# Placement of the sparse softmax exponentials in the scalar engine's second mixer pass

A Trainium2 kernel in raw Bass, reviewed for correctness before it was run.

## The reference

~~~python
import jax, jax.numpy as jnp
from jax import lax
import numpy as np
D_MODEL = 1024
BATCH = 1
SEQ = 1024
DEPTH = 1
RET_HEADS = 4
RET_DK = 128
RET_DV = 256
RET_CHUNK = 128
RET_QK = RET_HEADS * RET_DK
RET_V = RET_HEADS * RET_DV
ROPE_BASE = 10000.0
CONV_WIDTH = 1024
CONV_K = 3
IN_SPLITS = (RET_QK, RET_QK, RET_V, RET_V, CONV_WIDTH, CONV_WIDTH, CONV_WIDTH, D_MODEL, D_MODEL)
IN_WIDTH = 2 * RET_QK + 2 * RET_V + 3 * CONV_WIDTH + 2 * D_MODEL
PEER_HEADS = 8
PEER_NKEYS = 128
PEER_NEXPERTS = PEER_NKEYS * PEER_NKEYS
PEER_QDIM = 256
PEER_HALF = PEER_QDIM // 2
PEER_TOPK = 16
PEER_TOK_BLOCK = 128
PLE_DIM = 256
EPS = 1e-6
kernel_name = "hybrid_retention_shortconv_peer_block"
def rms_norm(x, g):
    xf = x.astype(jnp.float32)
    y = xf * lax.rsqrt(jnp.mean(xf * xf, axis=-1, keepdims=True) + EPS)
    return (y * g.astype(jnp.float32)).astype(x.dtype)
def rotary(x):
    s, half = x.shape[1], x.shape[-1] // 2
    inv = ROPE_BASE ** (-jnp.arange(half, dtype=jnp.float32) / half)
    ang = jnp.arange(s, dtype=jnp.float32)[:, None] * inv[None, :]
    cos = jnp.cos(ang)[None, :, None, :]
    sin = jnp.sin(ang)[None, :, None, :]
    x1, x2 = x[..., :half], x[..., half:]
    out = jnp.concatenate([x1 * cos - x2 * sin, x1 * sin + x2 * cos], axis=-1)
    return out.astype(x.dtype)
def chunkwise_retention(q, k, v):
    b, s, h, dk = q.shape
    dv = v.shape[-1]
    c = RET_CHUNK
    n = s // c
    log_gamma = jnp.log1p(-(2.0 ** (-5.0 - jnp.arange(h, dtype=jnp.float32))))
    pos = jnp.arange(c, dtype=jnp.float32)
    diff = pos[:, None] - pos[None, :]
    causal = diff >= 0
    decay = jnp.where(causal[None], jnp.exp(log_gamma[:, None, None] * jnp.where(causal, diff, 0.0)[None]), 0.0)
    xi = jnp.exp(log_gamma[:, None] * (pos[None, :] + 1.0))
    zeta = jnp.exp(log_gamma[:, None] * (c - 1.0 - pos[None, :]))
    chunk_decay = jnp.exp(log_gamma * c)
    qc = q.reshape(b, n, c, h, dk)
    kc = k.reshape(b, n, c, h, dk)
    vc = v.reshape(b, n, c, h, dv)
    scores = jnp.einsum('bnihd,bnjhd->bnhij', qc, kc).astype(jnp.float32) * decay[None, None]
    intra = jnp.einsum('bnhij,bnjhe->bnihe', scores, vc.astype(jnp.float32))
    kv = jnp.einsum('bnjhd,hj,bnjhe->bnhde', kc.astype(jnp.float32), zeta, vc.astype(jnp.float32))
    def step(state, kv_n):
        return state * chunk_decay[None, :, None, None] + kv_n, state
    init = jnp.zeros((b, h, dk, dv), jnp.float32)
    _, prev = lax.scan(step, init, jnp.moveaxis(kv, 1, 0))
    prev = jnp.moveaxis(prev, 0, 1)
    cross = jnp.einsum('bnihd,hi,bnhde->bnihe', qc.astype(jnp.float32), xi, prev)
    return (intra + cross).reshape(b, s, h, dv)
def head_group_norm(y):
    mu = jnp.mean(y, axis=-1, keepdims=True)
    yc = y - mu
    return yc * lax.rsqrt(jnp.mean(yc * yc, axis=-1, keepdims=True) + EPS)
def causal_short_conv(z, w, bias):
    width = z.shape[-1]
    y = lax.conv_general_dilated(z, w[:, None, :].astype(z.dtype), window_strides=(1,),
                                 padding=[(CONV_K - 1, 0)],
                                 dimension_numbers=('NWC', 'WIO', 'NWC'),
                                 feature_group_count=width)
    return y + bias.astype(z.dtype)
def peer_ffn(a, w_q, k1, k2, u, v):
    b, s, d = a.shape
    t = b * s
    af = a.reshape(t, d)
    q = (af @ w_q).reshape(t, PEER_HEADS, 2, PEER_HALF)
    s1 = jnp.einsum('thd,hnd->thn', q[:, :, 0], k1).astype(jnp.float32)
    s2 = jnp.einsum('thd,hnd->thn', q[:, :, 1], k2).astype(jnp.float32)
    v1, i1 = lax.top_k(s1, PEER_TOPK)
    v2, i2 = lax.top_k(s2, PEER_TOPK)
    cand_s = (v1[..., :, None] + v2[..., None, :]).reshape(t, PEER_HEADS, PEER_TOPK * PEER_TOPK)
    cand_i = (i1[..., :, None] * PEER_NKEYS + i2[..., None, :]).reshape(t, PEER_HEADS, PEER_TOPK * PEER_TOPK)
    top_s, top_pos = lax.top_k(cand_s, PEER_TOPK)
    idx = jnp.take_along_axis(cand_i, top_pos, axis=-1)
    gate = jax.nn.softmax(top_s, axis=-1)
    n_sel = PEER_HEADS * PEER_TOPK
    nb = t // PEER_TOK_BLOCK
    idx = idx.reshape(nb, PEER_TOK_BLOCK, n_sel)
    gate = gate.reshape(nb, PEER_TOK_BLOCK, n_sel)
    xb_all = af.reshape(nb, PEER_TOK_BLOCK, d)
    def block(args):
        xb, ib, gb = args
        ue = jnp.take(u, ib, axis=0)
        act = jax.nn.gelu(jnp.einsum('td,ted->te', xb, ue).astype(jnp.float32), approximate=False)
        ve = jnp.take(v, ib, axis=0)
        return jnp.einsum('te,ted->td', (gb * act).astype(xb.dtype), ve)
    out = lax.map(block, (xb_all, idx, gate))
    return out.reshape(b, s, d)
def setup_inputs(seed: int = 0) -> dict:
    key = jax.random.key(seed)
    ks = jax.random.split(key, 24)
    f32 = jnp.float32
    nrm = lambda k, shape, scale: jax.random.normal(k, shape, f32) * scale
    return {
        "x": nrm(ks[0], (BATCH, SEQ, D_MODEL), 1.0),
        "p": nrm(ks[1], (DEPTH, BATCH, SEQ, PLE_DIM), 1.0),
        "g_mix": 1.0 + nrm(ks[2], (DEPTH, D_MODEL), 0.01),
        "w_in": nrm(ks[3], (DEPTH, D_MODEL, IN_WIDTH), D_MODEL ** -0.5),
        "conv_w": nrm(ks[4], (DEPTH, CONV_K, CONV_WIDTH), CONV_K ** -0.5),
        "conv_b": nrm(ks[5], (DEPTH, CONV_WIDTH), 0.01),
        "w_ret_up": nrm(ks[6], (DEPTH, RET_V, D_MODEL), RET_V ** -0.5),
        "w_conv_up": nrm(ks[7], (DEPTH, CONV_WIDTH, D_MODEL), CONV_WIDTH ** -0.5),
        "w_out": nrm(ks[8], (DEPTH, D_MODEL, D_MODEL), D_MODEL ** -0.5),
        "g_ffn": 1.0 + nrm(ks[9], (DEPTH, D_MODEL), 0.01),
        "w_peer_q": nrm(ks[10], (DEPTH, D_MODEL, PEER_HEADS * PEER_QDIM), D_MODEL ** -0.5),
        "peer_k1": nrm(ks[11], (DEPTH, PEER_HEADS, PEER_NKEYS, PEER_HALF), PEER_HALF ** -0.5),
        "peer_k2": nrm(ks[12], (DEPTH, PEER_HEADS, PEER_NKEYS, PEER_HALF), PEER_HALF ** -0.5),
        "peer_u": nrm(ks[13], (DEPTH, PEER_NEXPERTS, D_MODEL), D_MODEL ** -0.5),
        "peer_v": nrm(ks[14], (DEPTH, PEER_NEXPERTS, D_MODEL), 0.5),
        "g_ple": 1.0 + nrm(ks[15], (DEPTH, D_MODEL), 0.01),
        "w_ple_proj": nrm(ks[16], (DEPTH, PLE_DIM, D_MODEL), PLE_DIM ** -0.5),
        "w_ple_gate": nrm(ks[17], (DEPTH, D_MODEL, D_MODEL), D_MODEL ** -0.5),
        "g_final": 1.0 + nrm(ks[18], (D_MODEL,), 0.01),
    }
def reference(x, p, g_mix, w_in, conv_w, conv_b, w_ret_up, w_conv_up, w_out, g_ffn,
              w_peer_q, peer_k1, peer_k2, peer_u, peer_v, g_ple, w_ple_proj, w_ple_gate, g_final):
    b, s, d = x.shape
    offsets = np.cumsum(IN_SPLITS)[:-1].tolist()
    h = x
    for i in range(DEPTH):
        a = rms_norm(h, g_mix[i])
        proj = a @ w_in[i]
        q, k, v, g_ret, cb, cc, ch, gate_r, gate_c = jnp.split(proj, offsets, axis=-1)
        q = rotary(q.reshape(b, s, RET_HEADS, RET_DK))
        k = rotary(k.reshape(b, s, RET_HEADS, RET_DK)) * (RET_DK ** -0.5)
        v = v.reshape(b, s, RET_HEADS, RET_DV)
        ret = head_group_norm(chunkwise_retention(q, k, v)).reshape(b, s, RET_V)
        ret = (jax.nn.silu(g_ret.astype(jnp.float32)) * ret).astype(x.dtype)
        y_ret = ret @ w_ret_up[i]
        z = causal_short_conv(cc * ch, conv_w[i], conv_b[i])
        y_conv = (cb * z) @ w_conv_up[i]
        merged = jax.nn.sigmoid(gate_r) * y_ret + jax.nn.sigmoid(gate_c) * y_conv
        h = h + merged @ w_out[i]
        h = h + peer_ffn(rms_norm(h, g_ffn[i]), w_peer_q[i], peer_k1[i], peer_k2[i], peer_u[i], peer_v[i])
        ple = p[i] @ w_ple_proj[i]
        h = h + jax.nn.sigmoid(rms_norm(h, g_ple[i]) @ w_ple_gate[i]) * ple
    return rms_norm(h, g_final)
_drawn_inputs = setup_inputs
def setup_inputs(seed=0):
    import zlib
    import numpy as np
    out = dict(_drawn_inputs(seed))
    spreads = {}
    factors = {'conv_b': 3.753, 'g_ffn': 2.716, 'g_ple': 8.0, 'g_final': 5.812}
    for name, (base, spread) in spreads.items():
        noise = np.random.default_rng([zlib.crc32(name.encode()), seed]).standard_normal(out[name].shape)
        drawn = base * np.exp(spread * noise) if base else spread * noise
        out[name] = __import__('jax').numpy.asarray(drawn.astype(out[name].dtype))
    for name, factor in factors.items():
        out[name] = (out[name] * factor).astype(out[name].dtype)
    return out
~~~

## The kernel before

This version deadlocked:

~~~text
DeadlockException: Deadlock detected!
simulate(): machine quiescent with 20 timeline(s) still parked — deadlock:
  core 0 I-12755: parked on SemWait { wait: SyncWait { sync_type: semaphore, id: 165, ant_name: Some("tops_ready"), wait_mode: sem_ge_imm, wait_value: Some(1), wait_reg: None }, receive_overhead_ns: 8 }
  core 0 I-12757: parked on DeviceAcquire { device: Engine { engine: Activation, component: WAIT_STAGE }, role: OTHER, parts: DeviceParts { mask: 65535, mode: 0 } }
  core 0 I-12759: parked on DeviceAcquire { device: Engine { engine: Activation, component: WAIT_STAGE }, role: OTHER, parts: DeviceParts { mask: 65535, mode: 0 } }
  core 0 I-12761: parked on DeviceAcquire { device: Engine { engine: Activation, component: WAIT_STAGE }, role: OTHER, parts: DeviceParts { mask: 65535, mode: 0 } }
  core 0 I-17718: parked on SemWait { wait: SyncWait { sync_type: semaphore, id: 105, ant_name: Some("main_drained0"), wait_mode: sem_ge_imm, wait_value: Some(66), wait_reg: None }, receive_overhead_ns: 11 }
  core 0 I-22867: parked on SemWait { wait: SyncWait { sync_type: semaphore, id: 103, ant_name: Some("tile_split"), wait_mode: sem_ge_reg, wait_value: None, wait_reg: Some("SP_tmp_244") }, receive_overhead_ns: 0 }
  core 0 I-658: parked on SemWait { wait: SyncWait { sync_type: semaphore, id: 102, ant_name: Some("hi_made"), wait_mode: sem_ge_imm, wait_value: Some(131), wait_reg: None }, receive_overhead_ns: 35 }
[cut]
~~~

Parts that the change does not touch are left out, as marked.

~~~python
import collections
from contextlib import ExitStack
import numpy as np
import concourse.bass as bass
from concourse import mybir
F32 = mybir.dt.float32
F32R = mybir.dt.float32r
BF16 = mybir.dt.bfloat16
U32 = mybir.dt.uint32
ALU = mybir.AluOpType
ACT = mybir.ActivationFunctionType
AX_X = mybir.AxisListType.X
P = 128
D = 1024
T = 1024
DC = D // P
HALF = 512
HEADS, DK, DV = 4, 128, 256
CHUNK = 128
NCH = T // CHUNK
PH, NKEYS, TOPK = 8, 128, 16
TT = T // P
PLE = 256
EPS = 1e-6
LOWEST = -3.0e38
NE = NKEYS
R_PAIR = 0
M1_PAIR = R_PAIR + 3 * HEADS
C_PAIR = M1_PAIR + DC
M2_PAIR = C_PAIR + 3 * DC // 2
O_PAIR = M2_PAIR + DC
Q_PAIR = O_PAIR + DC // 2
S1 = Q_PAIR + PH
A_PAIR = 2 * S1
B_PAIR = A_PAIR + NE // 2
P_PAIR = B_PAIR + NE // 2
F_PAIR = P_PAIR + 1
PAIRS = F_PAIR + DC // 2 - S1
P_TILE = 2 * B_PAIR
F_TILE = P_TILE + 2
P_MAIN = B_PAIR
F_MAIN = P_MAIN + DC // 2
NS = 3
TS = NS * P
TDN = T - TS
ND = TT - NS
HD = TDN // 2
TB = 32
NBLK = TDN // TB
EG = 4
NGRP = NE // EG
LEAD = 16
SPAN = 18
UDOTS = NS * P
DOTS = 2 * UDOTS
WIDTH = (TS, TDN)
START = (0, TS)
CHUNKS = (TS // CHUNK, TDN // CHUNK)
FULL = ((0, 0, HALF), (HALF, HALF, HALF))
PARTS = (((0, 0, TS),), ((0, 0, HD), (HALF, HD, HD)))
DENSE = PARTS[1]
PICKED_AT = 41
ACT_CASTS = 2 * (S1 + M1_PAIR) + 2
STAT_TURN = 2
TURN_AT = 22
NORM_TURN = 5
ACC = (0, 1, 0)
LAST_ROWS = 2 * S1 + NE - 8
SHIFT_ROWS = 2 * S1 + NE - 24
# ... lines 70 to 72 left out
A_DOTS = due(LAST_ROWS)
RING = tuple(range(8))
RING_END = (3, 4, 5, 6, 7)
RING_B = (3, 4, 5, 7, 8, 9, 10, 11, 12)
# ... lines 77 to 89 left out
HOMES, BEFORE, TURN = row_homes()
LAST_LOW = max(k for k in range(DOTS) if HOMES[k] < 3)
FIRST_HEAD = [("kT", 1), ("scores", 0), ("v0", 0), ("v1", 1), ("kv", 0)]
HEAD = [("o0", 0), ("o1", 1), ("mean", 0), ("kT", 1), ("scores", 0), ("var", 1), ("v0", 0), ("v1", 1), ("kv", 0)]
LAST = [("o0", 0), ("o1", 1), ("mean", 0), ("var", 1)]
# ... lines 95 to 108 left out
SCRATCH_R = (3 + 5 * (HEADS - 1) + 2, 2 + 4 * (HEADS - 1) + 2)
FILLED_R = sum(SCRATCH_R)
# ... lines 111 to 138 left out
def build(nc, x_t, p_t, stream, u_rows, v_rows, key_t, gains, conv_c, rope, head_c, shape_c, out_t,
          score_d, act_d, gate_d, res_d):
    with ExitStack() as ctx:
        def sem(name):
            return ctx.enter_context(nc.semaphore(name))
        def psum(name):
            return ctx.enter_context(nc.psum_tensor(name, [P, 2 * HALF], F32))
        base = (nc.sbuf_base + 31) // 32 * 32
        def region(start):
            at = [start]
# ... lines 149 to 154 left out
        K4 = 4096
        set1 = base
        set2 = set1 + 16 * K4
        res0 = set2 + 16 * K4
# ... lines 159 to 169 left out
        headz = lay("headz", [P, 2], F32)
        s_idx = lay("s_idx", [P, NS, P], U32)
        lay = region(ring0)
        raw = lay("raw", [P, 2, D], F32)
# ... lines 174 to 226 left out
        conv_end = lay("conv_end", [P, DC, 2], F32)
        s_top = lay("s_top", [P, NS, PH, TOPK], F32)
        lay = region(set2 + 48 * 1024)
        atok = [lay(f"atok{t}", [P, D], F32) for t in range(2)]
        s_ix = lay("s_ix", [P, NS, PH, 3 * TOPK], U32)
        lay = region(set2 + 61 * 1024)
        s_gate = lay("s_gate", [P, NS, P], F32)
        s_dot = lay("s_dot", [P, NS, P], F32)
        lay = region(set2 + 30 * 1024)
        keys0 = lay("keys0", [P, 2 * PH, NKEYS], F32)
# ... lines 237 to 242 left out
        lay = region(set1 + 40 * 1024)
        sc = lay("sc", [P, NS, 2 * PH, NKEYS], F32)
        lay = region(set1 + 40 * 1024)
        s_eq = lay("s_eq", [P, PH * TOPK, TOPK], BF16)
# ... lines 247 to 348 left out
        atok_in = sem("atok_in")
        tops_ready = sem("tops_ready")
        exp_done = sem("exp_done")
        picked_ready = sem("picked_ready")
        idx_ready = sem("idx_ready")
# ... lines 354 to 437 left out
        def _(pool):
# ... lines 439 to 457 left out
            def gather():
# ... lines 459 to 461 left out
                if k == 0:
                    pool.wait_ge(idx_ready, NS)
                    pool.wait_ge(atok_in, 2)
                if k == A_DOTS:
# ... lines 466 to 519 left out
        def _(pe):
# ... lines 521 to 628 left out
            def mixers(ps):
                base, at = S1 * ps, PARTS[ps]
                head(0, ps, True)
                if ps == 0:
# ... lines 633 to 648 left out
                def of_mix(pair, s, **more):
                    tile_mm(2 * pair + s, pair, s, mix_hi[ps], mix_lo[ps], parts=at, **more)
                of_a(base + M1_PAIR, 0, amid=variance)
                of_mix(base + M1_PAIR, 1, ready=2 * DC * ps)
                with pe.Fori(1, DC) as n:
                    of_a(base + M1_PAIR + n, 0)
                    of_mix(base + M1_PAIR + n, 1)
                with pe.Fori(0, DC // 2) as i:
                    for k in range(6):
                        of_a(base + C_PAIR + 3 * i + k // 2, k % 2)
                of_a(base + M2_PAIR, 0)
                pe.wait_ge(z_used, DC * ps + DC + 1)
                of_mix(base + M2_PAIR, 1)
                with pe.Fori(1, DC) as n:
                    of_a(base + M2_PAIR + n, 0)
                    of_mix(base + M2_PAIR + n, 1)
                with pe.Fori(0, DC // 2) as i:
                    for s in range(2):
                        of_a(base + O_PAIR + i, s, ready=2 * DC * ps + DC if s == 0 else None)
            pe.wait_ge(ones_set, 3)
            norm_mean(0, 0, 0)
# ... lines 670 to 681 left out
            pe.wait_ge(keys_in, 16)
            pe.wait_ge(atok_saved, NS)
            queries(0, 0, True)
            for h in range(1, STAT_TURN + 1):
# ... lines 686 to 759 left out
                last.then_inc(s_turned, 1)
            pe.wait_ge(s_out, 2)
            turn_back(0, 1, out0)
            for b in range(TURN_AT, TURN_AT + 2):
                group(b, b % 2)
            turn_back(1, 1, rows[13])
            with pe.Fori((TURN_AT + 2) // 2, NGRP // 2 - 1) as i:
                for u in range(2):
                    group(2 * i + u, u)
            group(NGRP - 2, 0)
            turn_back(2, 0, rows[9])
            group(NGRP - 1, 1)
            pe.wait_ge(b_drained, DC * NGRP + 2)
            def ple_part(n):
                s = n % 2
                if n % 4 == 0:
                    pe.wait_ge(tile_split, P_TILE + n // 4 + 1)
                    pe.wait_ge(row_lo, 4 * DC + 2)
                pe.wait_ge(main_drained[s], P_MAIN + n // 2 + 1)
                for c in range(2):
                    col = (n % 4 * 2 + c) * P
                    for wt, pt in ((w_hi, p_hi), (w_hi, p_lo), (w_lo, p_hi)):
                        for half in range(2):
                            last = pe.matmul(main[s][:, half * HALF:(half + 1) * HALF],
                                             wt[:, n // 4, col:col + P], pt[:, c, half * HALF:(half + 1) * HALF],
                                             start=(c == 0 and wt is w_hi and pt is p_hi),
                                             stop=(c == 1 and wt is w_lo))
                last.then_inc(tile_done if n % 4 == 3 else ple_filled, 1)
            ple_part(0)
            ple_part(1)
            pe.wait_ge(s_added, NS)
            norm_mean(4, 2, 0)
            for n in range(2, DC):
                ple_part(n)
            with pe.Fori(0, DC // 2) as i:
                for s in range(2):
                    tile_mm(F_TILE + 2 * i + s, F_MAIN + i, s, b_hi, b_lo, norm=4 if s == 0 else None)
            norm_mean(5, 2, 0)
        @block.scalar
        def _(act):
            def square(norm, c, ps, src):
                i = DC * norm + c
                if i > 1:
                    act.wait_ge(sq_added, i - 1)
                act.activation(sqb[ps][:, c % 2, :], src, ACT.Square).then_inc(sq_done, 1)
            def rough_rstd(ps, slot, done, count):
                act.activation(nt0[ps][:, :], slot[:, 0:(TS, TDN, T)[ps]], ACT.Ln, bias=eps_t[:, 0:1]).then_inc(done, 1)
                act.wait_ge(done, count + 1)
                act.activation(nt0[ps][:, :], nt0[ps][:, :], ACT.Exp, scale=-0.5).then_inc(done, 1)
            def norm_std(norm, ps, slot):
                act.wait_ge(stat_filled, norm + 1)
                rough_rstd(ps, scr[slot], std_done, 2 * norm)
            def hi_rows(dst, norm, ps):
                for c in range(DC):
                    act.wait_ge(row_made, norm * DC + c + 1)
                    act.copy(dst[:, c, :], rowb[ps][:, c % 4, :]).then_inc(row_hi, 1)
            def high_half(tile, pair, s):
                act.wait_ge(raw_in[s], 16 * pair + 16)
                act.wait_ge(tile_done, tile - 1)
                act.copy(w_hi[:, s, :], raw[:, s, :]).then_inc(hi_made, 1)
            def after(pair, s):
                high_half(2 * pair + s + 2, pair + 1, s)
            act.sem_inc(act_st[0], 16)
            act.sem_inc(act_st[1], 16)
            act.sem_inc(gate_st[0], 16)
            act.sem_inc(gate_st[1], 16)
            act.sem_inc(score_st[0], 16)
            act.sem_inc(score_st[1], 16)
            def load_head(hc):
                act.dma_start(headc[:, :], hc[:, 0:2 * CHUNK]).then_inc(headc_in, 16)
                act.dma_start(headz[:, :], hc[:, 2 * CHUNK:2 * CHUNK + 2]).then_inc(headc_in, 16)
            act.wait_ge(ones_set, 3)
            for c in range(DC):
                act.wait_ge(x_in[0][c], 16)
                square(0, c, 0, res_row(c, 0))
            load_head(head_c[0])
            norm_std(0, 0, 0)
            hi_rows(a_hi[0], 0, 0)
            def ret_hi(cs, ps):
                for c in cs:
                    act.wait_ge(ret_ready, 8 * ps + 2 * (c // 2) + 3)
                    act.copy(mix_hi[ps][:, c, :], res_row(c, ps)).then_inc(row_hi, 1)
            def head(h, ps, first=False, last=False):
                m = retention_scratch(h, ps)
                tile, heads, w = 2 * S1 * ps + 6 * h, HEADS * ps + h, WIDTH[ps]
                if not first:
                    for e in range(2):
                        act.wait_ge(scr_filled, m.filled(f"o{e}"))
                        act.wait_ge(ret_ready, 2 * heads - 1)
                        act.copy(y[ps][:, e, :], scr[e][:, 0:w]).then_inc(scr_drained[e], 1)
                if last:
                    ret_hi(range(0, 3), ps)
                if not last:
                    if not first:
                        act.wait_ge(states_ready, heads)
                        load_head(head_c[bass.ds(h, 1)].rearrange("a p n -> p (a n)"))
                    act.wait_ge(tile_done, tile + 3)
                    act.copy(alike(vrow[ps][:, :], ps), cols(main[0], ps)).then_inc(main_drained[0], 1)
                if not first:
                    for e in range(2):
                        act.wait_ge(centered, 2 * heads - 1 + e)
                        act.activation(sqb[ps][:, e, :], y[ps][:, e, :], ACT.Square).then_inc(ysq_ready, 1)
                if last:
                    ret_hi(range(3, 4), ps)
                if not last:
                    act.wait_ge(scr_filled, m.filled("kT"))
                    act.wait_ge(headc_in, 32 * heads + 32)
                    act.activation(ktok[ps][:, :, :].rearrange("p n k -> p (n k)"), scr[1][:, 0:w], ACT.Copy,
                                   scale=headz[:, 0:1]).then_inc(scr_drained[1], 1)
                if not first:
                    act.wait_ge(scr_filled, m.filled("var"))
                    rough_rstd(ps, scr[1], gstd_done, 2 * (heads - 1))
                if not last:
                    act.wait_ge(scr_filled, m.filled("v0"))
                    act.copy(vtok[ps][:, :, 0:P], scr[0][:, 0:w].rearrange("p (n k) -> p n k", n=CHUNKS[ps])) \
                        .then_inc(scr_drained[0], 1)
                    act.wait_ge(tile_done, tile + 4)
                    act.copy(alike(vrow[ps][:, :], ps), cols(main[1], ps)).then_inc(main_drained[1], 1)
                    act.wait_ge(tile_done, tile + 5)
                    if not first:
                        act.wait_ge(ret_ready, 2 * heads + 1)
                    act.activation(alike(g[ps][:, 0, :], ps), cols(main[0], ps), ACT.Sigmoid).then_inc(sig_ready, 1)
                    act.wait_ge(scr_filled, m.filled("v1"))
                    act.copy(vtok[ps][:, :, P:DV], scr[1][:, 0:w].rearrange("p (n k) -> p n k", n=CHUNKS[ps])) \
                        .then_inc(scr_drained[1], 1)
                    act.wait_ge(tile_done, tile + 6)
                    act.activation(alike(g[ps][:, 1, :], ps), cols(main[1], ps), ACT.Sigmoid).then_inc(sig_ready, 1)
            def mixers(ps, after_heads):
                base = S1 * ps
                head(0, ps, first=True)
                if ps == 0:
                    with act.Fori(1, HEADS) as h:
                        head(h, ps)
                else:
                    for h in range(1, HEADS):
                        head(h, ps)
                head(HEADS, ps, last=True)
                ret_hi(range(4, DC), ps)
                after_heads()
                def gate(tile, merged):
                    act.wait_ge(tile_done, tile + 1)
                    act.wait_ge(merged_done, merged)
                    act.activation(alike(sg[ps][:, :], ps), cols(main[0], ps), ACT.Sigmoid) \
                        .then_inc(main_drained[0], 1)
                done = 3 * DC * ps
                with act.Fori(0, DC) as n:
                    gate(2 * (base + M1_PAIR + n), done + n + 1)
                    if ps:
                        for s in range(2):
                            after(base + M1_PAIR + n, s)
                with act.Fori(0, DC // 2) as i:
                    for k in range(2):
                        pair = base + C_PAIR + 3 * i + (3 * k) // 2
                        act.wait_ge(tile_done, 2 * pair + k + 1)
                        act.wait_ge(merged_done, done + DC + 2 * i + k + 1)
                        act.copy(alike(sg[ps][:, :], ps), cols(main[k], ps)).then_inc(main_drained[k], 1)
                        if ps:
                            for tile in range(3 * k, 3 * k + 3):
                                after(base + C_PAIR + 3 * i + tile // 2, tile % 2)
                        act.wait_ge(z_ready, DC * ps + 2 * i + k + 1)
                        act.copy(row_of(mix_hi[ps], 2 * i + k), z[ps][:, :]).then_inc(z_hi, 1)
                with act.Fori(0, DC) as n:
                    gate(2 * (base + M2_PAIR + n), done + 2 * DC + n + 1)
                    if ps:
                        for s in range(2):
                            after(base + M2_PAIR + n, s)
                for c in range(DC):
                    act.wait_ge(merged_done, done + 2 * DC + c + 2)
                    act.copy(a_hi[ps][:, c, :], res_row(c, ps)).then_inc(row_hi, 1)
                for c in range(DC):
                    act.wait_ge(row_lo, 2 * DC * ps + DC + c + 1)
                    act.dma_start(res_row(c, ps), x_t[c * P:(c + 1) * P, START[ps]:START[ps] + WIDTH[ps]]) \
                        .then_inc(x_in[ps][c], 16)
                norm = 1 + 2 * ps
                with act.Fori(0, DC // 2) as i:
                    for s in range(2):
                        if ps:
                            after(base + O_PAIR + i, s)
                        act.wait_ge(main_drained[s], base + O_PAIR + i + 2)
                        act.wait_ge(sq_added, DC * norm + 2 * i + s - 1)
                        act.activation(sqb[ps][:, s, :], res_row(2 * i + s, ps), ACT.Square).then_inc(sq_done, 1)
                norm_std(norm, ps, 1)
                act.dma_start(keys[ps][:, :, :], key_t).then_inc(keys_in, 16)
                hi_rows(mix_hi[ps], norm, ps)
            def query(h, s, ps):
                act.wait_ge(tile_done, 2 * (S1 * ps + Q_PAIR + h) + s + 1)
                act.copy(alike(qrow[ps][:, s, :], ps), cols(main[s], ps)).then_inc(main_drained[s], 1)
                if ps:
                    after(S1 + Q_PAIR + h, s)
            mixers(0, lambda: None)
            kept = res_d.rearrange("p (c t) -> p c t", c=DC)
            for cs in (slice(0, 2), slice(2, DC)):
                act.dma_start(kept[:, cs, :], res[:, cs, 0:TS]).then_inc(res_st[cs.start // 2], 16)
            act.wait_ge(row_turned, DC)
            for t, slot in ((2, main[0]), (0, scr[0]), (1, scr[1])):
                act.copy(atok[t][:, :], slot[:, :]).then_inc(atok_saved, 1)
            act.wait_ge(res_st[0], 16)
            def scores_in(h, s):
                m = query_scratch(h, 0)
                act.wait_ge(scr_filled, m.filled(f"s{s}"))
                act.copy(sc[:, :, 2 * h + s, :], scr[1][:, 0:TS].rearrange("p (t n) -> p t n", t=NS)) \
                    .then_inc(sc_in, 1)
                act.wait_ge(sc_in, 2 * h + s + 1)
                act.sem_inc(scr_drained[1], 1)
            query(0, 0, 0)
            query(0, 1, 0)
            scores_in(0, 0)
            for q in norm_lo:
                act.wait_ge(q, 8)
            for h in range(1, PH):
                if h <= STAT_TURN:
                    for c in range(DC // STAT_TURN * (h - 1), DC // STAT_TURN * h):
                        act.wait_ge(x_in[1][c], 16)
                        square(2, c, 1, res_row(c, 1))
                query(h, 0, 0)
                scores_in(h - 1, 1)
                query(h, 1, 0)
                scores_in(h, 0)
                if h == STAT_TURN + 1:
                    act.wait_ge(states_ready, HEADS)
                    load_head(head_c[0])
                    norm_std(2, 1, 0)
                if h > STAT_TURN + 1:
                    for c in range(4 * (h - STAT_TURN - 2), min(DC, 4 * (h - STAT_TURN - 1))):
                        act.wait_ge(row_made, 2 * DC + c + 1)
                        act.copy(a_hi[1][:, c, :], rowb[1][:, c % 4, :]).then_inc(row_hi, 1)
            scores_in(PH - 1, 1)
            def tokens_up():
                m = retention_scratch(HEADS, 1)
                act.wait_ge(scr_drained[0], m.drained("mean"))
                act.wait_ge(scr_drained[1], m.drained("var"))
                act.copy(scr[1][:, :], atok[0][:, :]).then_inc(atok_in, 1)
                act.copy(scr[0][:, :], atok[1][:, :]).then_inc(atok_in, 1)
                for t in range(NS):
                    act.wait_ge(tops_ready, t + 1)
                    act.activation(s_top[:, t, :, :], s_top[:, t, :, :], ACT.Exp).then_inc(exp_done, 1)
            mixers(1, tokens_up)
            def scores_out(h, s):
                m = query_scratch(h, 1)
                act.wait_ge(scr_filled, m.filled(f"s{s}"))
                act.wait_ge(score_st[s], 16 * h + 16)
                act.copy(stage[:, s, :], scr[1][:, 0:TDN]).then_inc(scr_drained[1], 1)
                act.wait_ge(scr_drained[1], m.drained(f"s{s}"))
                act.dma_start(score_d[:, :, bass.ds(2 * h + s, 1), :].rearrange("t p a n -> p t (a n)"),
                              stage[:, s, :].rearrange("p (t n) -> p t n", t=ND)).then_inc(score_st[s], 16)
            query(0, 0, 1)
            query(0, 1, 1)
            scores_out(0, 0)
            with act.Fori(1, PH) as h:
                query(h, 0, 1)
                scores_out(h - 1, 1)
                query(h, 1, 1)
                scores_out(h, 0)
            scores_out(PH - 1, 1)
            def softmax(n, values):
                act.wait_ge(tops_ready, n + 1)
                act.activation(values[:, :, :], values[:, :, :], ACT.Exp).then_inc(exp_done, 1)
            def load_scores(j):
                act.dma_start(scores[:, :, :], score_d[j].rearrange("p h n -> p h n")).then_inc(score_in, 16)
            for s in range(2):
                act.wait_ge(score_st[s], 16 * PH + 16)
            load_scores(0)
            def gelu(e):
                s = e % 2
                act.wait_ge(tile_done, 2 * A_PAIR + e + 1)
                act.wait_ge(act_st[s], 16 * (e // 2) + 16)
                act.activation(actb[:, s, :].rearrange("p (a t) -> p a t", a=2),
                               main[s][:, :].rearrange("p (a t) -> p a t", a=2)[:, :, 0:HD], ACT.Gelu) \
                    .then_inc(main_drained[s], 1)
                act.wait_ge(main_drained[s], A_PAIR + e // 2 + 2)
                act.dma_start(act_d[e], actb[:, s, :]).then_inc(act_st[s], 16)
            def weigh_hots(m):
                j, q = divmod(m, 16)
                for w in range(2):
                    act.wait_ge(hot_made, 2 * m + w + 1)
                    for k in range(4):
                        col = 8 * q + 4 * w + k
                        ins = act.activation(oh[:, 4 * w + k, :], hot[:, 4 * w + k, 0:P], ACT.Copy,
                                             scale=packed[j % 2][:, 2, col:col + 1])
                    ins.then_inc(oh_act, 1)
            def gates_out(m):
                block = m // 4
                buf = gbuf[block % 2]
                if m % 4 == 0:
                    act.wait_ge(gate_st[block % 2], 16 * (block // 2) + 16)
                for w in range(2):
                    at = 8 * (m % 4) + 4 * w
                    act.wait_ge(gates_filled, 2 * m + w + 3)
                    act.copy(buf[:, :, at:at + 4].rearrange("p e t -> p t e"),
                             scr[1][:, w * HALF:(w + 1) * HALF].rearrange("p (t e) -> p t e", t=4)) \
                        .then_inc(gates_drained, 1)
                if m % 4 == 3:
                    act.wait_ge(gates_drained, 2 * m + 4)
                    act.dma_start(gate_d[block].rearrange("p e t -> p (e t)"),
                                  buf[:, :, :].rearrange("p e t -> p (e t)")).then_inc(gate_st[block % 2], 16)
            def sparse_gelu(t):
                act.wait_ge(dot_done, P * (t + 1))
                act.activation(s_dot[:, t, :], s_dot[:, t, :], ACT.Gelu).then_inc(s_gelu, 1)
            def load_act(b, k):
                u = b % 2
                act.dma_start(h32[u][:, k, :], act_d[EG * b + k]).then_inc(act_in[k], 16)
            def load_gates(b, dst):
                act.dma_start(dst[:, :, :, :].rearrange("p b e t -> p b (e t)"),
                              gate_d[:, :, EG * b:EG * (b + 1), :].rearrange("b p e t -> p b (e t)")) \
                    .then_inc(gate_ins, 16)
            def v_cast(n):
                b, k = divmod(n, EG)
                act.wait_ge(raw_in[n % 2], 16 * (B_PAIR + n // 2) + 16)
                act.copy(v_hi[b % 2][:, k, :], raw[:, n % 2, :]).then_inc(v_hi_made, 1)
            def h_cast(b, k):
                act.wait_ge(h32_ready, EG * b + k + 1)
                act.copy(h_hi[b % 2][:, k, :], h32[b % 2][:, k, :]).then_inc(hhi_ready, 1)
            swap_at = min(m for m in range(16 * ND) if due(2 * S1 + tile_of(m) - 1) > 2 * P)
            for e in range(NE):
                if e == 0:
                    sparse_gelu(0)
                gelu(e)
                if e + 2 < NE:
                    after(A_PAIR + e // 2, e % 2)
                j, k = divmod(e - LEAD, SPAN)
                if e == LEAD - 1:
                    softmax(NS, sel_v)
                    load_scores(1)
                if 0 <= j < ND:
                    if 1 <= k <= 16:
                        gates_out(16 * j + k - 1)
                    if k < 16:
                        weigh_hots(16 * j + k)
                        if 16 * j + k == swap_at:
                            act.wait_ge(dot_done, 2 * P)
                            act.copy(scr[0][:, :], atok[2][:, :]).then_inc(atok_in, 1)
                            sparse_gelu(1)
                    if k == SPAN - 1 and j + 1 < ND:
                        softmax(NS + j + 1, sel_v)
                        if j + 2 < ND:
                            load_scores(j + 2)
                if e == LEAD + SPAN * ND + 4:
                    sparse_gelu(2)
                if e == NE - 5:
                    act.wait_ge(dot_done, LAST_LOW + 1)
                    for k in range(EG):
                        load_act(0, k)
                if e == NE - 4:
                    for i, q in enumerate(gate_st):
                        act.wait_ge(q, 16 + 16 * ((NBLK + 1 - i) // 2))
                    load_gates(0, gate_first)
                if e == NE - 2:
                    v_cast(0)
            for k in range(EG):
                h_cast(0, k)
            act.wait_ge(tile_done, 2 * B_PAIR)
            load_gates(1, gate_in)
            act.wait_ge(dot_done, A_DOTS)
            for k in range(EG):
                load_act(1, k)
            act.wait_ge(gates_drained, 32 * ND + 2)
            act.dma_start(res[:, :, 0:TS], kept).then_inc(res_in, 16)
            v_cast(1)
            v_cast(2)
            v_cast(3)
            for b in range(NGRP - 1):
                act.wait_ge(b_filled, DC * b + 8)
                if b == 5:
                    act.wait_ge(dot_done, UDOTS + P)
                    act.copy(out0[:, :], scr[0][:, :]).then_inc(s_out, 1)
                if b == TURN_AT - 1:
                    act.wait_ge(dot_done, UDOTS + 2 * P)
                    act.copy(rows[13][:, :], scr[1][:, :]).then_inc(s_out, 1)
                if b:
                    for k in range(EG):
                        load_act(b + 1, k)
                for k in range(EG):
                    v_cast(EG * (b + 1) + k)
                    h_cast(b + 1, k)
                if b + 2 < NGRP:
                    load_gates(b + 2, gate_in)
            act.wait_ge(dot_done, DOTS)
            act.copy(rows[9][:, :], scr[0][:, :]).then_inc(s_out, 1)
            for c in range(2):
                act.dma_start(p_raw[:, c, :], p_t[c * P:(c + 1) * P, :]).then_inc(p_in[c], 16)
            act.wait_ge(b_filled, DC * (NGRP - 1) + 8)
# ... lines 1141 to 1143 left out
            def ple_out(n):
# ... lines 1145 to 1149 left out
                act.copy(ple[:, n, :], main[s][:, :]).then_inc(main_drained[s], 1)
            act.wait_ge(s_added, NS)
            for c in range(DC):
                act.wait_ge(b_drained, DC * (NGRP - 1) + c + 3)
# ... lines 1154 to 1175 left out
        def _(dve):
# ... lines 1177 to 1265 left out
            def rank_sparse(n):
                h, t = divmod(n, NS)
                dve.wait_ge(sc_in, 2 * h + 2)
                return rank((sc[:, t, 2 * h, :], sc[:, t, 2 * h + 1, :]), s_v16, s_left, s_cand, s_candl,
                            lambda a, at: s_ix[:, t, h, a * TOPK + at:a * TOPK + at + 8],
                            lambda at: s_top[:, t, h, at:at + 8])
            def sparse_parts():
                for n in range(NS * PH):
                    yield from rank_sparse(n)
                    yield
# ... lines 1276 to 1279 left out
            def pick_begin(values, sums):
                settled()
                steps.then(dve.tensor_copy(sums[:, :], values[:, :, 0:1].rearrange("p h a -> p (h a)")))
                steps.then(dve.tensor_tensor(values, values, sums[:, :].unsqueeze(2).to_broadcast([P, PH, TOPK]),
                                             ALU.subtract))
                dve.sem_inc(tops_ready, 1)
            def pick_places(ix, at):
                settled()
# ... lines 1288 to 1305 left out
            def pick_end(n, values, sums, dst):
                dve.wait_ge(exp_done, n + 1)
                settled()
                steps.then(dve.tensor_reduce(sums[:, :], values, AX_X, ALU.add))
# ... lines 1310 to 1312 left out
            def pick_sparse(t, key):
# ... lines 1314 to 1320 left out
                steps.mark(dve.scalar_tensor_tensor(s_idx[:, t, :], s_picked[:, 0, :], float(NKEYS), s_picked[:, 1, :],
                                                    ALU.mult, ALU.add))
                pick_end(t, s_top[:, t, :, :], s_gsum, s_gate[:, t, :])
                settled()
                dve.sem_inc(idx_ready, 1)
# ... lines 1326 to 1454 left out
            def mixers(ps, spare):
                base = S1 * ps
                dve.wait_ge(rope_in[ps], 32)
                head(0, ps, first=True)
# ... lines 1459 to 1469 left out
                def gated(n):
                    pair = base + M1_PAIR + n
                    dve.wait_ge(main_drained[0], pair + 2)
                    dve.wait_ge(tile_done, 2 * pair + 2)
# ... lines 1474 to 1476 left out
                    dve.sem_inc(merged_done, 1)
                    spare(2 * (M1_PAIR + n) + 1)
                def conv(i):
                    for k in range(2):
                        tiles = [3 * k, 3 * k + 1, 3 * k + 2]
                        s_ch, s_cb = tiles[1] % 2, tiles[2] % 2
                        pairs = [base + C_PAIR + 3 * i + t // 2 for t in tiles]
                        pair_ch, pair_cb = pairs[1], pairs[2]
                        j = 2 * i + k
# ... lines 1486 to 1514 left out
                def merge(n):
                    pair = base + M2_PAIR + n
                    r = res_row(n, ps)
                    dve.wait_ge(main_drained[0], pair + 2)
# ... lines 1519 to 1526 left out
                def add_out(i):
                    norm = 1 + 2 * ps
                    for s in range(2):
                        r = res_row(2 * i + s, ps)
                        at = DC * norm + 2 * i + s
                        dve.wait_ge(tile_done, 2 * (base + O_PAIR + i) + s + 1)
                        dve.tensor_tensor(alike(r, ps), cols(main[s], ps), alike(r, ps), ALU.add) \
                            .then_inc(main_drained[s], 1)
# ... lines 1535 to 1552 left out
                else:
                    for n in range(DC):
                        gated(n)
                        if n < 2:
                            rank_some(10 if n == 0 else 8 * NS * PH)
                        if n == 1:
                            for t in range(NS):
                                pick_begin(s_top[:, t, :, :], s_gsum)
                        if 2 <= n:
                            pick_sparse(*divmod(n - 2, 2))
                    for i in range(DC // 2):
                        conv(i)
                    for n in range(DC - 1):
                        merge(n)
                dve.wait_ge(tile_done, 2 * (base + M2_PAIR + DC - 1) + 1)
                lo_of(ps, 2 * DC, a_lo[ps], a_hi[ps], range(DC - 1))
                merge(DC - 1)
# ... lines 1570 to 1626 left out
            for j in range(ND + 1):
# ... lines 1628 to 1648 left out
                if j < ND:
                    pick(NS + j)
            dot(A_DOTS - at_dot[0])
            weigh_sparse(2)
# ... lines 1653 to 1743 left out
def kernel(x, p, g_mix, w_in, conv_w, conv_b, w_ret_up, w_conv_up, w_out, g_ffn, w_peer_q, peer_k1,
# ... lines 1745 to 1783 left out
    ins = [nc.dram_tensor(k, v.shape, F32, kind="ExternalInput").ap() for k, v in arrays.items()]
    out_t = nc.dram_tensor("out_t", (D, T), F32, kind="ExternalOutput").ap()
    score_d = nc.dram_tensor("score_d", (ND, P, 2 * PH, NKEYS), F32, kind="Internal").ap()
    act_d = nc.dram_tensor("act_d", (NE, P, TDN), F32, kind="Internal").ap()
    gate_d = nc.dram_tensor("gate_d", (NBLK, P, NKEYS, TB), F32, kind="Internal").ap()
    res_d = nc.dram_tensor("res_d", (P, DC * TS), F32, kind="Internal").ap()
# ... lines 1790 to 1793 left out
~~~

## The change

The second pass finishes ranking and picks the sparse tokens' experts on the vector engine in the gaps of its first merge loop. The scalar engine must supply the exponentials of the top scores to that pick. This version takes the three exponentials out of `tokens_up` and puts them inside the second pass's gate loop, after the third gate. That loop is unrolled in Python for the second pass, and the first pass keeps its hardware loop.

~~~diff
--- before.py
+++ after.py
@@ -901,13 +901,20 @@
                     act.wait_ge(merged_done, merged)
                     act.activation(alike(sg[ps][:, :], ps), cols(main[0], ps), ACT.Sigmoid) \
                         .then_inc(main_drained[0], 1)
                 done = 3 * DC * ps
-                with act.Fori(0, DC) as n:
-                    gate(2 * (base + M1_PAIR + n), done + n + 1)
-                    if ps:
+                if ps == 0:
+                    with act.Fori(0, DC) as n:
+                        gate(2 * (base + M1_PAIR + n), done + n + 1)
+                else:
+                    for n in range(DC):
+                        gate(2 * (base + M1_PAIR + n), done + n + 1)
                         for s in range(2):
                             after(base + M1_PAIR + n, s)
+                        if n == 2:
+                            for t in range(NS):
+                                act.wait_ge(tops_ready, t + 1)
+                                act.activation(s_top[:, t, :, :], s_top[:, t, :, :], ACT.Exp).then_inc(exp_done, 1)
                 with act.Fori(0, DC // 2) as i:
                     for k in range(2):
                         pair = base + C_PAIR + 3 * i + (3 * k) // 2
                         act.wait_ge(tile_done, 2 * pair + k + 1)
@@ -989,11 +996,8 @@
                 act.wait_ge(scr_drained[0], m.drained("mean"))
                 act.wait_ge(scr_drained[1], m.drained("var"))
                 act.copy(scr[1][:, :], atok[0][:, :]).then_inc(atok_in, 1)
                 act.copy(scr[0][:, :], atok[1][:, :]).then_inc(atok_in, 1)
-                for t in range(NS):
-                    act.wait_ge(tops_ready, t + 1)
-                    act.activation(s_top[:, t, :, :], s_top[:, t, :, :], ACT.Exp).then_inc(exp_done, 1)
             mixers(1, tokens_up)
             def scores_out(h, s):
                 m = query_scratch(h, 1)
                 act.wait_ge(scr_filled, m.filled(f"s{s}"))
~~~

## The check

The check is the build for the chip, then a run in the instruction-level simulator with its race detector on. The run must end, and the outputs must be finite and agree with the reference within bounds. The ways it can end:

A. it passes
B. a data race: two accesses to the same memory (SBUF, PSUM or DRAM) that nothing orders, a PSUM bank conflict among them
C. a semaphore race: a wait that different increments can meet, or an increment or clear that is not ordered with a wait and can change what the wait sees
D. deadlock or hang: instructions wait on each other for ever, whether the build finds the cycle, the simulator stops, or the run times out
E. NaN or inf turns up in an output or on the way
F. wrong values: finite, but they differ from the reference by more than the check allows
G. a read of memory that was never written or still holds another tile's data, or an access out of bounds
H. the build refuses the kernel: no space, an operand or instruction that the hardware rules do not allow, or a check of the builder such as low-precision accumulation
I. the chip stops the program with an error

## The review, before the run

**Old cycle.** The scalar engine sat in `tokens_up` on `tops_ready >= 1`. The vector engine posts `tops_ready` only in `pick_begin`, after `gated(1)`. `gated(0)` waits `main_drained[0] >= pair + 2`, with pair = S1 + M1_PAIR = 52 + 12 = 64. That is 66, the value in the deadlock report. The increment comes from the gate that stood behind the exponentials.

**New order, scalar side.** The sequence is gate(0), two `after`, gate(1), two `after`, gate(2), two `after`, then three waits on `tops_ready`.
- gate(2) needs `merged_done >= 24 + 3 = 27`. gate(0) of the first pass waits for 1, so there is one initial credit. The first pass adds 24 and `gated(0)`, `gated(1)` add two, which makes 27.
- `after(66, 1)` is `high_half(135, 67, 1)` and needs `tile_done >= 134`, so tile 133 must finish. Its bank `main[1]` is freed by `gated(1)`. Tile 132 needs `main[0]`, freed around gate(1).
- None of these waits depends on `gated(2)` or later.

**New order, vector side.** `gated(1)` is followed by `rank_some(8 * NS * PH)` and three `pick_begin` calls, which raise `tops_ready` to 3. Ranking needs only `sc_in`, complete since the first pass's queries. The first `exp_done` wait should be in `pick_sparse(0, 1)` at n = 3, after `gated(3)`. `gated(3)` needs gate(3), which follows the exponentials, and these need only the counts already posted. If `pick_end` were reached at n = 2 it would still be safe, because gate(2) and the exponentials do not wait for that pick. The cycle is closed.

**Counts.** `tops_ready` and `exp_done` each get three increments here. `softmax(NS, sel_v)` later waits for 4, and `pick_end(n)` waits for n + 1. Moving the block leaves the numbering intact. In the first pass the `if ps == 0` branch is the old loop body.

**Data on `s_top`.** The vector engine writes it in ranking and in the subtraction. `pick_begin` calls `settled()` and passes each operation through `steps.then` before `dve.sem_inc(tops_ready, 1)`. The scalar engine rewrites it in place with `.then_inc(exp_done, 1)`. The vector engine reads it after `dve.wait_ge(exp_done, n + 1)`. Both directions are ordered, provided `steps.then` waits for its operation, as its use suggests.

**`sc` and `s_eq` overlay.** Both start at `set1 + 40 * 1024`. `sc` is 24 KiB and `s_eq` 4 KiB. All ranking ends at n = 1 and the picks begin at n = 2 on the same engine, so the overlay is safe with the visible `settled()` calls.

**Gathers.** `gather` at k = 0 waits `idx_ready >= 3` and `atok_in >= 2`. The token copies stay in `tokens_up`, ahead of the gates, and the old run got past them. The third `idx_ready` comes after `gated(7)`, which calls `spare(39)`. `PICKED_AT = 41` is just past that, so GpSimd should not block on the indices while splitting tiles the gate loop still needs.

**PSUM.** `scr[1]` and `scr[0]` carry `atok[0]` and `atok[1]` from `tokens_up`. The exponentials touch only SBUF. `main` and `scr` are separate tensors, so the moved block adds no bank conflict.

**Unrolling.** The loop variable becomes an integer, so waits become immediates. Register arithmetic and shapes do not matter here.

**Numerics.** The exponentials still act on scores with the maximum subtracted, once per token tile.

**Least trusted.** The place is what follows the gate loop: the interleave of `gather`, `dot` and `due` with the tile splits, and the reuse of `scr[1]` for norm 3 and the second pass's scores while tile 0's 128 dots must be finished. The old run stopped before any of it, and the relevant waits are in omitted lines. A second hang or a race there would show only now. The visible constants (`PICKED_AT`, `swap_at`, the `dot_done` waits) agree with one another, and nothing visible contradicts them.

Chances: A 58, B 9, C 2, D 16, E 2, F 8, G 3, H 1, I 1.

Forecast: A.

## The result

The version failed with a semaphore race.

~~~text
SemaphoreRace: Activation (I-12759) increments semaphore 102:hi_made from 130 to 131 and is not ordered after Pool (I-656)'s wait for it >= 130, which can be met by Pool (I-654) (incremented it to 130) and also by this update: on hardware the wait may pass after either.
~~~

## The repair

A later version passed the same check. Against the failing version:

~~~diff
--- before.py
+++ after.py
@@ -902,18 +902,20 @@
                     act.activation(alike(sg[ps][:, :], ps), cols(main[0], ps), ACT.Sigmoid) \
                         .then_inc(main_drained[0], 1)
                 done = 3 * DC * ps
                 if ps == 0:
                     with act.Fori(0, DC) as n:
                         gate(2 * (base + M1_PAIR + n), done + n + 1)
                 else:
                     for n in range(DC):
                         gate(2 * (base + M1_PAIR + n), done + n + 1)
+                        if n == 0:
+                            act.wait_ge(tile_split, ACT_CASTS)
                         for s in range(2):
                             after(base + M1_PAIR + n, s)
                         if n == 2:
                             for t in range(NS):
                                 act.wait_ge(tops_ready, t + 1)
                                 act.activation(s_top[:, t, :, :], s_top[:, t, :, :], ACT.Exp).then_inc(exp_done, 1)
                 with act.Fori(0, DC // 2) as i:
                     for k in range(2):
                         pair = base + C_PAIR + 3 * i + (3 * k) // 2
~~~

## Why

**Who raises `hi_made`.** Each high half of a weight tile adds one. `high_half` on the scalar engine ends in `.then_inc(hi_made, 1)`. The message indicates that Pool makes high halves too, since Pool I-654 took the count to 130. Two engines therefore feed one counter, one after the other.

**Where the work changes hands.** S1 = 52 and M1_PAIR = 12, so `ACT_CASTS = 2 * (S1 + M1_PAIR) + 2` is 130. `after(pair, s)` calls `high_half(2 * pair + s + 2, pair + 1, s)`. The first such call in the scalar block's code order is in `mixers(1, tokens_up)`, at n = 0 and s = 0. Its pair is 52 + 12 = 64, so it is `high_half(130, 65, 0)`. Tiles 0 to 129 account for the first 130 counts, and this copy is the 131st. That is the update from 130 to 131 which the tool names.

**What that copy waits for.**
- `gate` at n = 0 waits for `tile_done` >= 129, so tile 128 has been multiplied.
- `act.wait_ge(tile_done, tile - 1)` is again 129. It frees slot 0 of `w_hi`, which tile 128 used.
- `raw_in[0]` >= 16 * 65 + 16 says that tile 130's raw data is in slot 0.

None of these mentions tile 129, which sits in slot 1. Its cast on Pool, and Pool's wait for that cast, may still be pending.

**How the message arises.** Pool I-656 waits for `hi_made` >= 130, meaning that Pool's own copy I-654 has finished. If the scalar copy of tile 130 lands while Pool's copy of tile 129 is unfinished, the count goes from 129 to 130 by the wrong increment and the wait passes. In the run Pool's increment came first. The checker objects because nothing orders the scalar update after the wait.

**Not new in this change.** The earlier version had the same `after` calls behind the same waits. There the exponentials in `tokens_up` come before the gate loop in code order. The scalar engine parked on `tops_ready`, so its first `high_half` never ran. Moving the exponentials broke that deadlock and let the engine reach the unordered handover. Unrolling the loop has nothing to do with the race. It gives the repair a place where `n == 0` can be tested in Python.

**The repair.** Both added lines act together: `if n == 0:` and `act.wait_ge(tile_split, ACT_CASTS)`. `ple_part` waits for `tile_split` to reach `P_TILE + n // 4 + 1`, that is, tile number plus one, before it uses a tile. By the same numbering a count of 130 should mean that tile 129 is fully split. If Pool raises `tile_split` after the low half, which needs the high half, its wait for `hi_made` >= 130 has already passed. The scalar increment can then no longer meet that wait.

Once is enough for this handover. The visible scalar code goes on casting tiles 130 to 335 in order, so no second engine is seen to raise those counts; who casts the tiles after 335 is not printed. On that reading this is a cure and not a silencing, because it adds the missing order. The diff holds nothing else, and the later version passed.

**Not settled.** Pool's split loop and the increments of `tile_split` are in lines left out, so that Pool uses I-656 to guard tile 129's low half is inferred from the values. The message says that the wait can be met by either update, so no omitted line orders Pool's increment to 130 before the scalar one. No printed line does.

## On a chip

It could do harm: if tile 130's scalar copy finished before Pool's copy of tile 129, Pool's wait would pass early and the low half could be computed from a stale high half, giving wrong values with no error. This rests on the code, on the tool's "on hardware the wait may pass after either", and on the Trainium skill's "Trainium Architecture — The Big Picture", by which engines run in parallel and synchronise only through semaphores. Whether the timing ever falls that way was not run; in the simulated run Pool's increment came first.

## The review in hindsight

The deadlock analysis was right: the failing run got past the old stall, and the repaired version, which keeps the moved exponentials, passed.

The miss is in the counts: "`tops_ready` and `exp_done` each get three increments here." That sentence is right, but the tally covered only the semaphores of the moved block. `hi_made`, which every `after` in the gate loop raises, was never counted, though the review worked out `high_half(135, 67, 1)` and its `tile_done` wait. That wait was used to rule out a hang, not to ask who else raises the counter.

The review also looked too late for fresh ground: "The place is what follows the gate loop" and "The old run stopped before any of it". The old run had stopped before the gate loop itself, so its first `after` was just as untried.

Pool's lines are left out, but the handover was visible. `ACT_CASTS` is 130, the scalar block's first cast is tile 130, and the old report shows a wait for `hi_made` at 131. So another engine had to supply the first 130 counts. Neither wait in `high_half` covers tile 129.

## What to carry to other kernels

When one counting semaphore is raised first by one engine and then by another, check the handover: for `>=` waits, whether the second engine's first increment is ordered after the first engine's last increment or after every wait meant for it. Waits for a free buffer and for loaded input need not give that order, because they may speak of other tiles, as here. After a deadlock is removed, treat all code behind the old stall as never run, starting at the very next instruction, and count every semaphore it raises.
